# A change to a kernel

A Trainium2 kernel in Tile. Each change is traced through the code before it is run; then its result is given, and at the end why.

## The reference

~~~python
import math
import jax, jax.numpy as jnp
from jax import lax
import numpy as np
D_MODEL = 1024
BATCH = 1
SEQ = 1024
DEPTH = 1
CHUNK = 64
Q_BLOCK = 128
CONV_WIDTH = D_MODEL // 2
CONV_K = 3
DA_HEADS = 4
DA_HEAD_DIM = 64
DA_V_DIM = 2 * DA_HEAD_DIM
DA_QK_WIDTH = 2 * DA_HEADS * DA_HEAD_DIM
DA_V_WIDTH = DA_HEADS * DA_V_DIM
D_FF = 2816
ROPE_THETA = 10000.0
NORM_EPS = 1e-6
LAMBDA_STD = 0.1
IN_SPLITS = [CONV_WIDTH, CONV_WIDTH, CONV_WIDTH, DA_QK_WIDTH, DA_QK_WIDTH, DA_V_WIDTH, D_MODEL, D_MODEL]
IN_WIDTH = sum(IN_SPLITS)
kernel_name = "hybrid_conv_diffattn_macaron_block"
def rms_norm(x, g):
    xf = x.astype(jnp.float32)
    y = xf * lax.rsqrt(jnp.mean(xf * xf, axis=-1, keepdims=True) + NORM_EPS)
    return (y * g.astype(jnp.float32)).astype(x.dtype)
def swiglu(x, w_gate, w_up, w_down):
    return (jax.nn.silu(x @ w_gate) * (x @ w_up)) @ w_down
def rope_tables(seq, dim):
    inv_freq = 1.0 / (ROPE_THETA ** (jnp.arange(0, dim, 2, dtype=jnp.float32) / dim))
    ang = jnp.arange(seq, dtype=jnp.float32)[:, None] * inv_freq[None, :]
    return jnp.cos(ang)[:, None, :], jnp.sin(ang)[:, None, :]
def apply_rope(x, cos, sin):
    xf = x.astype(jnp.float32)
    x1, x2 = jnp.split(xf, 2, axis=-1)
    out = jnp.concatenate([x1 * cos - x2 * sin, x2 * cos + x1 * sin], axis=-1)
    return out.astype(x.dtype)
def short_gated_conv(xc, b_gate, c_gate, conv_w):
    z = c_gate * xc
    rhs = conv_w[:, None, :].astype(z.dtype)
    zc = lax.conv_general_dilated(z, rhs, window_strides=(1,), padding=[(CONV_K - 1, 0)],
                                  dimension_numbers=('NWC', 'WIO', 'NWC'),
                                  feature_group_count=z.shape[-1])
    return b_gate * zc
def diff_attention(q, k, v, lam):
    bsz, seq = q.shape[0], q.shape[1]
    nb = seq // Q_BLOCK
    scale = 1.0 / math.sqrt(DA_HEAD_DIM)
    k_chunk = jnp.arange(seq) // CHUNK
    qb = q.reshape(bsz, nb, Q_BLOCK, 2 * DA_HEADS, DA_HEAD_DIM).transpose(1, 0, 2, 3, 4)
    def block(args):
        q_blk, blk_idx = args
        s = jnp.einsum('bqhd,bkhd->bhqk', q_blk, k).astype(jnp.float32) * scale
        q_chunk = (blk_idx * Q_BLOCK + jnp.arange(Q_BLOCK)) // CHUNK
        mask = k_chunk[None, :] <= q_chunk[:, None]
        s = jnp.where(mask[None, None], s, -jnp.inf)
        p = jax.nn.softmax(s, axis=-1).reshape(bsz, DA_HEADS, 2, Q_BLOCK, seq)
        a = p[:, :, 0] - lam * p[:, :, 1]
        return jnp.einsum('bhqk,bkhe->bqhe', a.astype(v.dtype), v)
    o = lax.map(block, (qb, jnp.arange(nb)))
    return o.transpose(1, 0, 2, 3, 4).reshape(bsz, seq, DA_HEADS, DA_V_DIM)
def setup_inputs(seed: int = 0) -> dict:
    key = jax.random.key(seed)
    ks = jax.random.split(key, 24)
    f32 = jnp.float32
    def w(k, shape, fan_in):
        return jax.random.normal(k, shape, f32) * (fan_in ** -0.5)
    def gain(k, shape):
        return 1.0 + 0.02 * jax.random.normal(k, shape, f32)
    L = DEPTH
    return {
        "x": jax.random.normal(ks[0], (BATCH, SEQ, D_MODEL), f32),
        "norm_ffn1": gain(ks[1], (L, D_MODEL)),
        "ffn1_gate": w(ks[2], (L, D_MODEL, D_FF), D_MODEL),
        "ffn1_up": w(ks[3], (L, D_MODEL, D_FF), D_MODEL),
        "ffn1_down": w(ks[4], (L, D_FF, D_MODEL), D_FF),
        "norm_mix": gain(ks[5], (L, D_MODEL)),
        "w_in": w(ks[6], (L, D_MODEL, IN_WIDTH), D_MODEL),
        "b_gate": 0.01 * jax.random.normal(ks[7], (L, 2 * D_MODEL), f32),
        "conv_w": w(ks[8], (L, CONV_K, CONV_WIDTH), CONV_K),
        "w_conv_out": w(ks[9], (L, CONV_WIDTH, D_MODEL), CONV_WIDTH),
        "lambda_q1": LAMBDA_STD * jax.random.normal(ks[10], (L, DA_HEAD_DIM), f32),
        "lambda_k1": LAMBDA_STD * jax.random.normal(ks[11], (L, DA_HEAD_DIM), f32),
        "lambda_q2": LAMBDA_STD * jax.random.normal(ks[12], (L, DA_HEAD_DIM), f32),
        "lambda_k2": LAMBDA_STD * jax.random.normal(ks[13], (L, DA_HEAD_DIM), f32),
        "subln_g": gain(ks[14], (L, DA_V_DIM)),
        "w_attn_out": w(ks[15], (L, DA_V_WIDTH, D_MODEL), DA_V_WIDTH),
        "w_o": w(ks[16], (L, D_MODEL, D_MODEL), D_MODEL),
        "norm_ffn2": gain(ks[17], (L, D_MODEL)),
        "ffn2_gate": w(ks[18], (L, D_MODEL, D_FF), D_MODEL),
        "ffn2_up": w(ks[19], (L, D_MODEL, D_FF), D_MODEL),
        "ffn2_down": w(ks[20], (L, D_FF, D_MODEL), D_FF),
        "norm_final": gain(ks[21], (D_MODEL,)),
    }
def reference(x, norm_ffn1, ffn1_gate, ffn1_up, ffn1_down, norm_mix, w_in, b_gate, conv_w,
              w_conv_out, lambda_q1, lambda_k1, lambda_q2, lambda_k2, subln_g, w_attn_out, w_o,
              norm_ffn2, ffn2_gate, ffn2_up, ffn2_down, norm_final):
    bsz, seq, _ = x.shape
    cos, sin = rope_tables(seq, DA_HEAD_DIM)
    split_pts = list(np.cumsum(IN_SPLITS)[:-1])
    h = x
    for l in range(DEPTH):
        h = h + 0.5 * swiglu(rms_norm(h, norm_ffn1[l]), ffn1_gate[l], ffn1_up[l], ffn1_down[l])
        u = rms_norm(h, norm_mix[l])
        proj = u @ w_in[l]
        xc, bg, cg, q, k, v, g_conv, g_attn = jnp.split(proj, split_pts, axis=-1)
        y_conv = short_gated_conv(xc, bg, cg, conv_w[l]) @ w_conv_out[l]
        q = apply_rope(q.reshape(bsz, seq, 2 * DA_HEADS, DA_HEAD_DIM), cos, sin)
        k = apply_rope(k.reshape(bsz, seq, 2 * DA_HEADS, DA_HEAD_DIM), cos, sin)
        v = v.reshape(bsz, seq, DA_HEADS, DA_V_DIM)
        lambda_init = 0.8 - 0.6 * math.exp(-0.3 * l)
        lam = (jnp.exp(jnp.sum(lambda_q1[l].astype(jnp.float32) * lambda_k1[l].astype(jnp.float32)))
               - jnp.exp(jnp.sum(lambda_q2[l].astype(jnp.float32) * lambda_k2[l].astype(jnp.float32)))
               + lambda_init)
        o = diff_attention(q, k, v, lam)
        o = rms_norm(o, subln_g[l]) * (1.0 - lambda_init)
        y_attn = o.reshape(bsz, seq, DA_V_WIDTH) @ w_attn_out[l]
        g_conv = jax.nn.sigmoid(g_conv + b_gate[l, :D_MODEL])
        g_attn = jax.nn.sigmoid(g_attn + b_gate[l, D_MODEL:])
        h = h + (g_conv * y_conv + g_attn * y_attn) @ w_o[l]
        h = h + 0.5 * swiglu(rms_norm(h, norm_ffn2[l]), ffn2_gate[l], ffn2_up[l], ffn2_down[l])
    return rms_norm(h, norm_final)
_drawn_inputs = setup_inputs
def setup_inputs(seed=0):
    import zlib
    import numpy as np
    out = dict(_drawn_inputs(seed))
    spreads = {}
    factors = {'norm_ffn1': 4.77,
     'b_gate': 26.346,
     'lambda_q1': 200.0,
     'subln_g': 41.768,
     'norm_ffn2': 21.657,
     'norm_final': 20.915,
     'lambda_q2': 43.28,
     'lambda_k2': 8.0}
    for name, (base, spread) in spreads.items():
        noise = np.random.default_rng([zlib.crc32(name.encode()), seed]).standard_normal(out[name].shape)
        drawn = base * np.exp(spread * noise) if base else spread * noise
        out[name] = __import__('jax').numpy.asarray(drawn.astype(out[name].dtype))
    for name, factor in factors.items():
        out[name] = (out[name] * factor).astype(out[name].dtype)
    return out
~~~

## The kernel

This version passes the check below. Parts that the changes do not touch are left out, as marked.

~~~python
import math
from collections import deque
from contextlib import ExitStack
import numpy as np
import concourse.bass as bass
import concourse.tile as tile
from concourse import mybir
from concourse._compat import with_exitstack
from concourse.masks import make_identity
F32 = mybir.dt.float32
F32R = mybir.dt.float32r
AF = mybir.ActivationFunctionType
ALU = mybir.AluOpType
AX = mybir.AxisListType
P = 128
SEQ = 1024
TH = 512
D = 1024
DFF = 2816
NFP = DFF // 256
NWP = 20
EPS = 1e-6
HEADS = 4
LAM_INIT = 0.8 - 0.6 * math.exp(-0.3 * 0)
NEG_BIG = -1.5e38
C_G1, C_GM, C_G2, C_GF = 0, 8, 16, 24
C_BG = 32
C_CW = 48
C_SUB = 60
C_N = 61
SCHEME = {
# ... lines 32 to 39 left out
ORDER_PAIR = (2, 4, 5, 3, 1, 7, 6)
ORDER_RES = (5, 3, 1, 7, 4, 2, 6)
class Blocks:
    def __init__(self, k, nk):
        self.k, self.nk = k, nk
        self.q = [[None, None], [None, None]]
        self.made = {}
        self.left = {}
    def tiles(self, i):
        k = self.k
        if i not in self.made:
            self.made[i] = (k.t("Q", [P, self.nk, TH], F32R), k.t("Q", [P, self.nk, TH], F32R))
        hi, lo = self.made[i]
        def one(c):
            k.combo(SCHEME[i][1], lambda kk, t: self.q[kk][t][:, c, :], hi[:, c], lo[:, c], k.b_hi_act, k.b_lo_pool, "b")
        return [lambda c=c: one(c) for c in range(self.nk)]
    def plan(self, i):
        if i in self.left or i in self.made:
            return
        self.left[i] = deque()
        def first():
            self.left[i].extend(self.tiles(i))
        self.left[i].append(None)
        def step():
            l = self.left[i]
            if not l:
                return
            if l[0] is None:
                l.popleft()
                first()
            l.popleft()()
        for _ in range(self.nk):
            self.k.bg.append(step)
        self.step = step
    def get(self, i):
        if i not in self.left and i not in self.made:
            self.plan(i)
        l = self.left[i]
        if l and l[0] is None:
            l.popleft()
            l.extend(self.tiles(i))
        while l:
            l.popleft()()
        return self.made[i]
class K:
    BUFS = {"Q": 18, "A": 4, "F": 4, "C": 10, "Sa": 2, "Sb": 2}
    AHEAD = 4
    BG = 4
    HP = 400
# ... lines 89 to 92 left out
    def __init__(self, ctx, tc, io):
        self.tc = tc
        self.nc = tc.nc
        self.io = io
        self.n = 0
        ep = lambda **kw: ctx.enter_context(tc.tile_pool(**kw))
        self.sb = ep(name="sb", bufs=1)
        self.psum = ep(name="psum", bufs=1, space=bass.MemoryType.PSUM)
        self.dram = ep(name="dram", bufs=1, space=bass.MemoryType.DRAM)
        self.acc = {}
        self.queue = deque()
        self.bg = deque()
        self.rot = self.na = 0
        self.half = None
    def t(self, tag, shape, dtype=F32, bufs=None):
        self.n += 1
        return self.sb.tile(shape, dtype, tag=tag, name=f"{tag}_{self.n}", bufs=bufs or self.BUFS.get(tag, 1))
    def C(self, dtype=F32):
        return self.t("C", [P, TH], dtype)
    PS_BUFS = {"ps": 2, "sc": 2, "ot": 1, "at": 1}
    def ps(self, tag="ps"):
        self.n += 1
        w = SEQ if tag == "sc" else TH
        return self.psum.tile([P, w], F32, tag=tag, name=f"{tag}_{self.n}", bufs=self.PS_BUFS[tag])
    def psd(self):
        kind = ("ps", "sc", "half", "at", "ot", "sc", "half", "ps")[self.rot % 8]
        self.rot += 1
        if kind == "half":
            return self.half
        r = self.ps(kind)
        if kind == "sc":
            self.half = r[:, TH:]
            return r[:, :TH]
        return r
    def dt(self, name, shape):
        return self.dram.tile(shape, F32, tag=name, name=name)
    def submit(self, prep, run):
        self.queue.append((run, prep()))
        if len(self.queue) > self.AHEAD:
            self.step()
    def step(self):
        run, a = self.queue.popleft()
        run(a)
    def flush(self):
        while self.queue:
            self.step()
        self.rot, self.half = 0, None
    def background(self, n=None):
        for _ in range(min(len(self.bg), n or self.BG)):
            self.bg.popleft()()
    def share(self, key, frac):
        a = self.acc.get(key, 0.0) + frac
        hit = a >= 1.0 - 1e-9
        self.acc[key] = a - 1.0 if hit else a
        return hit
    def tt(self, out, a, b, op, pool=0.0, key="tt"):
        e = self.nc.gpsimd if self.share(key, pool) else self.nc.vector
        e.tensor_tensor(out, a, b, op)
    def split(self, src, hi, lo, hi_act=1.0, lo_pool=0.0, key="s"):
        if self.share(key + "h", hi_act):
            self.nc.scalar.copy(hi, src)
        else:
            self.nc.vector.tensor_copy(hi, src)
        self.tt(lo, src, hi.bitcast(F32), ALU.subtract, lo_pool, key + "l")
    def combo(self, terms, get, hi, lo, hi_act, lo_pool, key):
        a = get(terms[0][0], terms[0][1])
        if len(terms) == 2:
# ... lines 160 to 165 left out
            if len(a.shape) == 3:
                s = s.rearrange("p (a b) -> p a b", b=a.shape[2])
            self.tt(s, a, b, ALU.add if terms[1][2] > 0 else ALU.subtract, self.add_pool, "add")
            a = s
        self.split(a, hi, lo, hi_act, lo_pool, key)
    def make_a(self, i, get, nk):
        self.na += 1
        o = self.t("AF"[self.na % 2], [P, 2, nk, P], F32R)
        self.combo(SCHEME[i][0], get, o[:, 0], o[:, 1], 1.0, self.lo_pool, "a")
        return o
    def mm3(self, ps, a, b, nk):
        hi, lo = b
        mm = self.nc.tensor.matmul
        for k in range(nk):
            mm(ps, a[:, 0, k], hi[:, k], start=k == 0, stop=False)
            mm(ps, a[:, 0, k], lo[:, k], start=False, stop=False)
            mm(ps, a[:, 1, k], hi[:, k], start=False, stop=k == nk - 1)
    def load_raw(self, src):
        r = self.t("Q", [P, 2, 8, P])
        self.nc.sync.dma_start(r, src)
        return r
    def plain_jobs(self, raws, H, dones, evac):
        made, acc = {}, {}
        def job(x, o, t, kk, n):
            def prep():
                if t == 0:
                    self.na += 1
                    a = made[x, o, kk] = self.t("AF"[self.na % 2], [P, 2, 4, P], F32R)
                    self.split(raws[x][:, o, 4 * kk : 4 * kk + 4, :], a[:, 0], a[:, 1], 1.0, 0.5, "pa")
                return made[x, o, kk]
            def run(a):
                hi, lo = H(kk, t)
                if n == 0:
                    acc[x, o, t] = self.psd()
                ps = acc[x, o, t]
                mm = self.nc.tensor.matmul
                for q in range(4):
                    mm(ps, a[:, 0, q], hi[:, q], start=n == 0 and q == 0, stop=False)
                    mm(ps, a[:, 0, q], lo[:, q], start=False, stop=False)
                    mm(ps, a[:, 1, q], hi[:, q], start=False, stop=n == 1 and q == 3)
                self.background()
                if n == 1:
# ... lines 208 to 210 left out
            return prep, run
        return [job(x, o, t, kk, n) for t in range(2) for n, kk in enumerate((0, 1)) for x in range(len(raws)) for o in range(2)]
    def pair_jobs(self, raw, B, done, order=ORDER_PAIR):
        nc = self.nc
# ... lines 215 to 218 left out
        def job(n, i):
            def prep():
                return self.make_a(i, lambda o, k: raw[:, o, 4 * k : 4 * k + 4, :], 4)
            def run(a):
# ... lines 223 to 228 left out
                for (o, t, s) in SCHEME[i][2]:
                    if (o, t) not in C:
                        C[o, t] = self.C()
                        if s > 0:
                            nc.scalar.copy(C[o, t], ps)
                        else:
                            nc.scalar.mul(C[o, t], ps, -1.0)
                    else:
                        nc.vector.tensor_tensor(C[o, t], C[o, t], ps, ALU.add if s > 0 else ALU.subtract)
                    left[o, t] -= 1
                    if left[o, t] == 0:
                        done(o, t, C[o, t])
            return prep, run
        return [job(n, i) for n, i in enumerate(order)]
    def two(self, a, b, first):
        if first:
            return [a[0], b[0], a[1], b[1]] + a[2:] + b[2:]
        return [x for ab in zip(a, b) for x in ab]
    def res_chunk(self, B, Wq, h, nk, scale, done=None, pre=None):
        nc = self.nc
        last = {}
        for i in ORDER_RES:
            for (o, t, s) in SCHEME[i][2]:
                last[o, t] = i
        def job(n, i, j):
            def prep():
                if n == 0 and j == 0:
                    B.get(i)
                if j == 0 and n + 1 < 7:
                    B.plan(ORDER_RES[n + 1])
                return self.make_a(i, lambda o, k: Wq[o][k][:, :nk, j * P : (j + 1) * P], nk)
            def run(a):
                b = B.get(i)
                ps = self.psd()
                self.mm3(ps, a, b, nk)
                self.background(2 if done is None else None)
                for (o, t, s) in SCHEME[i][2]:
                    hs = h[o][t][:, j, :]
                    nc.vector.scalar_tensor_tensor(hs, ps, scale * s, hs, ALU.mult, ALU.add)
                    if done is not None and last[o, t] == i:
                        done(o, t, j)
            return prep, run
        for n, i in enumerate(ORDER_RES):
            if n == 4 and pre is not None:
                pre()
            for j in range(4):
                self.submit(*job(n, i, j))
    def rstd(self, ps, n, width, light=False):
        nc = self.nc
        y = self.C()[:, :width]
        v = self.C()[:, :width]
        nc.scalar.activation(y, ps, AF.Abs_reciprocal_sqrt, bias=self.eps, scale=1.0 / n)
        nc.vector.tensor_scalar(v, ps, 0.5 / n, 0.5 * EPS, ALU.mult, ALU.add)
        a = self.C()[:, :width]
        if light:
            nc.scalar.activation(a, y, AF.Square)
            nc.gpsimd.tensor_tensor(v, a, v, ALU.mult)
        else:
            nc.vector.tensor_tensor(a, y, y, ALU.mult)
            nc.vector.tensor_tensor(v, a, v, ALU.mult)
        nc.vector.scalar_tensor_tensor(a, v, -1.5, y, ALU.add, ALU.mult)
        return a
    def setup(self):
        nc = self.nc
        self.cst = self.t("cst", [P, C_N])
        nc.sync.dma_start(self.cst, self.io["consts"])
        self.ones = self.t("ones", [P, P])
        nc.vector.memset(self.ones, 1.0)
        self.eps = self.t("eps", [P, 1])
        nc.vector.memset(self.eps, EPS)
        self.ng = self.t("ng", [P, 32])
        nc.vector.tensor_scalar(self.ng, self.cst[:, 0:32], -1.0, None, ALU.mult)
    def ffn_loads(self, wg, wu):
        return [self.load_raw(wg[0]), self.load_raw(wu[0])]
    def ffn_in(self, raws, B, wg, wu, gd, plain=None):
        nc = self.nc
        for j in range(NFP):
            rg, ru = raws
            G = {}
            def gate_done(o, t, c, G=G):
                G[o, t] = c
                nc.scalar.activation(c, c, AF.Silu)
            def up_done(o, t, c, G=G, j=j):
                g = G[o, t]
                self.tt(g, g, c, ALU.mult, 0.75, "gu")
                nc.sync.dma_start(gd[o][t][:, j, :], g)
            if j == 0 and plain is not None:
                jobs = self.plain_jobs((rg, ru), plain[0], (gate_done, up_done), plain[1])
            else:
                jobs = self.two(self.pair_jobs(rg, B, gate_done), self.pair_jobs(ru, B, up_done), False)
            for n, (p, r) in enumerate(jobs):
                if n == 2 and j + 1 < NFP:
                    raws = [self.load_raw(wg[j + 1]), self.load_raw(wu[j + 1])]
                self.submit(p, r)
    CH = ((0, 4), (4, 8), (8, 11))
    def ffn_out(self, hsrc, gd, wd, done, pre=None):
        nc = self.nc
        h = [[None, None], [None, None]]
        for c, (j0, j1) in enumerate(self.CH):
            nk = j1 - j0
            B = Blocks(self, nk)
            Wq = [[None, None], [None, None]]
            for i in ORDER_RES:
                for (k, t, s) in SCHEME[i][1]:
                    if B.q[k][t] is None:
                        B.q[k][t] = self.t("Q", [P, nk, TH])
                        nc.sync.dma_start(B.q[k][t], gd[k][t][:, j0:j1, :])
                for (o, k, s) in SCHEME[i][0]:
                    if Wq[o][k] is None:
                        Wq[o][k] = self.t("Q", [P, nk, TH])
                        nc.sync.dma_start(Wq[o][k], wd[k, o, :, j0:j1, :])
                for (o, t, s) in SCHEME[i][2]:
                    if h[o][t] is None:
                        h[o][t] = self.t("Q", [P, 4, TH])
                        nc.sync.dma_start(h[o][t], hsrc[o][t])
            if c == len(self.CH) - 1:
                done.h = h
                self.res_chunk(B, Wq, h, nk, 0.5, done, pre)
            else:
                self.res_chunk(B, Wq, h, nk, 0.5)
    def load_h(self, src):
        h = [[None, None], [None, None]]
        for t in range(2):
            for o in range(2):
                h[o][t] = self.t("Q", [P, 4, TH])
                self.nc.sync.dma_start(h[o][t], src[o][t])
        return h
class Finish:
    def __init__(self, k, gcol, spill):
        self.k, self.gcol, self.spill = k, gcol, spill
        self.h = None
        self.st, self.cnt = {}, {0: 0, 1: 0}
        self.B = Blocks(k, 4)
    def __call__(self, o, t, j):
        k, nc = self.k, self.k.nc
        src = self.h[o][t][:, j, :]
        sq = k.C()
        nc.scalar.activation(sq, src, AF.Square)
        if t not in self.st:
            self.st[t] = sq
        else:
            k.tt(self.st[t], self.st[t], sq, ALU.add)
        if self.B.q[o][t] is None:
            self.B.q[o][t] = k.t("Q", [P, 4, TH])
        c = self.gcol + 4 * o + j
        nc.scalar.activation(self.B.q[o][t][:, j, :], src, AF.Copy, scale=k.ng[:, c : c + 1])
        if self.spill is not None and j == 3:
            nc.sync.dma_start(self.spill[o][t], self.h[o][t])
        self.cnt[t] += 1
        if self.cnt[t] == 8:
            k.bg.append(lambda: self.scale(t))
            for a in range(2):
                for b in range(4):
                    k.bg.append(lambda a=a, b=b: self.apply(t, a, b))
            self.after(t)
    def scale(self, t):
        k = self.k
        ps = k.psd()
        with k.tc.high_priority(offset=k.HP):
            k.nc.tensor.matmul(ps, k.ones, self.st[t], start=True, stop=True)
            self.r = k.rstd(ps, D, TH)
    def apply(self, t, a, b):
        u = self.B.q[a][t][:, b, :]
        with self.k.tc.high_priority(offset=self.k.HP):
            self.k.tt(u, u, self.r, ALU.mult, 0.35, "u")
    def after(self, t):
        for i in (2, 4) if t == 0 else (5,):
            self.B.plan(i)
class Start:
    def __init__(self, k, x, wg, wu):
        nc = k.nc
        self.k = k
        self.h = [[k.t("Q", [P, 4, TH]) for _ in range(2)] for _ in range(2)]
        self.raws = [k.t("Q", [P, 2, 8, P]) for _ in range(2)]
        self.r, self.s = {}, {}
        self.B = Blocks(k, 4)
        self.B.q = self.h
        for t in range(2):
            for o in range(2):
                for j in (0, 2):
                    nc.sync.dma_start(self.h[o][t][:, j : j + 2], x[o][t][:, j : j + 2])
                    if t == 0:
                        q = 4 * o + 0
                        if j == 0:
                            nc.sync.dma_start(self.raws[0][:, 0, q : q + 4], wg[:, 0, q : q + 4])
                if t == 0:
                    nc.sync.dma_start(self.raws[0][:, 1, q : q + 4], wg[:, 1, q : q + 4])
                    nc.sync.dma_start(self.raws[1][:, :, q : q + 4], wu[:, :, q : q + 4])
    def gain(self, o, j):
        return self.k.ng[:, C_G1 + 4 * o + j : C_G1 + 4 * o + j + 1]
    def operand(self, o, t):
        k, nc = self.k, self.k.nc
        if (o, t) not in self.s:
            hi, lo = self.s[o, t] = k.t("Q", [P, 4, TH], F32R), k.t("Q", [P, 4, TH], F32R)
            for j in range(4):
                src = self.h[o][t][:, j]
                nc.scalar.activation(hi[:, j], src, AF.Copy, scale=self.gain(o, j))
                nc.vector.scalar_tensor_tensor(lo[:, j], src, self.gain(o, j), hi[:, j].bitcast(F32), ALU.mult, ALU.subtract)
            if o == 1:
                self.norm(t)
        return self.s[o, t]
    def norm(self, t):
        k, nc = self.k, self.k.nc
        st = {}
        def square(o, j):
            sq = k.C()
            nc.scalar.activation(sq, self.h[o][t][:, j], AF.Square)
            if not st:
                st[0] = sq
            else:
                k.tt(st[0], st[0], sq, ALU.add, 1.0, "st")
        for o in range(2):
            for j in range(4):
                square(o, j)
        ps = k.psd()
        nc.tensor.matmul(ps, k.ones, st[0], start=True, stop=True)
        self.r[t] = k.rstd(ps, D, TH)
        def apply(o, j):
            u = self.h[o][t][:, j]
            nc.vector.scalar_tensor_tensor(u, u, self.gain(o, j), self.r[t], ALU.mult, ALU.mult)
        for o in range(2):
            for j in range(4):
                k.bg.append(lambda o=o, j=j: apply(o, j))
        for i in (2, 4) if t == 0 else (5,):
            self.B.plan(i)
    def evac(self, c, ps, t):
        self.k.nc.vector.tensor_tensor(c, ps, self.r[t], ALU.mult)
class FinishMix(Finish):
    def __init__(self, k, gcol, spill):
        super().__init__(k, gcol, spill)
        self.ud = {x: k.dt(f"ud{x[0]}{x[1]}", [P, 4, TH]) for x in ((0, 1), (1, 0))}
    def apply(self, t, a, b):
        super().apply(t, a, b)
        if a != t:
            self.k.nc.sync.dma_start(self.ud[a, t][:, b, :], self.B.q[a][t][:, b, :])
class FinishOut(Finish):
    def apply(self, t, a, b):
        super().apply(t, a, b)
        self.k.nc.sync.dma_start(self.k.io["out"][a, t, :, b, :], self.B.q[a][t][:, b, :])
    def after(self, t):
        pass
class Mixer:
    def __init__(self, k):
        self.k = k
        d = k.dt
        self.qk = {(w, p): d(f"qk{w}{p}", [4, 64, SEQ]) for w in "qk" for p in range(2)}
        self.vd = [d(f"vd{h}", [P, SEQ]) for h in range(HEADS)]
        self.yd = [[d(f"yd{a}{t}", [P, 2, TH]) for t in range(2)] for a in range(2)]
        self.od = [[d(f"od{a}{t}", [P, 2, TH]) for t in range(2)] for a in range(2)]
        self.gd = [[d(f"gd{w}{j}", [P, 4, TH]) for j in range(4)] for w in range(2)]
        self.zd = [d(f"zd{j}", [P, SEQ]) for j in range(4)]
    def constants(self):
        k, nc = self.k, self.k.nc
        self.ident = k.t("ident", [P, P])
        make_identity(nc, self.ident)
        mm = k.C()
        nc.gpsimd.memset(mm[:, 0:192], 0.0)
        nc.gpsimd.memset(mm[0:1, 0:64], 1.0)
        nc.gpsimd.memset(mm[0:1, 128:192], NEG_BIG)
        self.mask = k.t("msk", [P, 192], F32R)
        nc.vector.tensor_copy(self.mask, mm[:, 0:192])
        lam = k.C()
        lv = k.C()[:, 0:256]
        nc.sync.dma_start(lv, k.io["lambdas"])
        nc.vector.tensor_tensor(lam[:, 0:64], lv[:, 0:64], lv[:, 64:128], ALU.mult)
        nc.vector.tensor_tensor(lam[:, 64:128], lv[:, 128:192], lv[:, 192:256], ALU.mult)
        ls = k.t("lams", [P, 4])
        nc.vector.tensor_reduce(ls[:, 0:2], lam[:, 0:128].rearrange("p (a b) -> p a b", b=64), AX.X, ALU.add)
        nc.scalar.activation(ls[:, 2:4], ls[:, 0:2], AF.Exp)
        self.nlam = k.t("nlam", [P, 1])
        nc.vector.tensor_tensor(self.nlam, ls[:, 3:4], ls[:, 2:3], ALU.subtract)
        nc.vector.tensor_scalar(self.nlam, self.nlam, LAM_INIT, None, ALU.subtract)
        self.gsub = k.t("gsub", [P, 1])
        nc.vector.tensor_scalar(self.gsub, k.cst[:, C_SUB : C_SUB + 1], -(1.0 - LAM_INIT), None, ALU.mult)
    def rope_done(self, which, p):
        k, nc = self.k, self.k.nc
        X = {}
        def done(o, t, c):
            X[o, t] = c
            if (1 - o, t) not in X:
                return
            x1, x2 = X[0, t], X[1, t]
            cos, sin = self.cs[:, 0, t * TH : (t + 1) * TH], self.cs[:, 1, t * TH : (t + 1) * TH]
            b, d = k.C(), k.C()
            tt = lambda *a: k.tt(*a, 0.5, "rope")
            tt(b, x2, sin, ALU.mult)
            tt(d, x1, sin, ALU.mult)
            tt(x1, x1, cos, ALU.mult)
            tt(x2, x2, cos, ALU.mult)
            tt(x1, x1, b, ALU.subtract)
            tt(x2, x2, d, ALU.add)
            dst = self.qk[which, p]
            for hh, x in ((0, x1), (1, x2)):
                for c4 in range(4):
                    nc.sync.dma_start(dst[c4, 32 * hh : 32 * hh + 32, t * TH : (t + 1) * TH], x[32 * c4 : 32 * c4 + 32, :])
        return done
    def v_done(self, p):
        def done(o, t, c):
            self.k.nc.sync.dma_start(self.vd[2 * p + o][:, t * TH : (t + 1) * TH], c)
        return done
    def conv_done(self, j):
        k, nc = self.k, self.k.nc
        X, Z = {}, {}
        def done(o, t, c):
            X[o, t] = c
            if (1 - o, t) not in X:
                return
            z = Z[t] = k.t("C", [P, TH + 2])
            k.tt(z[:, 2:], X[1, t], X[0, t], ALU.mult, 1.0, "z")
            if len(Z) < 2:
                return
            nc.gpsimd.memset(Z[0][:, 0:2], 0.0)
            nc.vector.tensor_copy(Z[1][:, 0:2], Z[0][:, TH:])
            w = lambda a: k.cst[:, C_CW + 3 * j + a : C_CW + 3 * j + a + 1]
            for th in range(2):
                zc, z = X[0, th], Z[th]
                nc.scalar.mul(zc, z[:, 2:], w(2))
                nc.vector.scalar_tensor_tensor(zc, z[:, 1 : TH + 1], w(1), zc, ALU.mult, ALU.add)
                nc.vector.scalar_tensor_tensor(zc, z[:, 0:TH], w(0), zc, ALU.mult, ALU.add)
                nc.sync.dma_start(self.zd[j][:, th * TH : (th + 1) * TH], zc)
        return done
    def bg_done(self, jp):
        k, nc = self.k, self.k.nc
        def done(o, t, c):
            zc = k.C()
            nc.sync.dma_start(zc, self.zd[2 * jp + o][:, t * TH : (t + 1) * TH])
            k.tt(c, c, zc, ALU.mult, 1.0, "bg")
            nc.sync.dma_start(self.yd[jp][t][:, o, :], c)
        return done
    def gate_bias(self, w, j, o):
        c = C_BG + 8 * w + j + 4 * o
        return self.k.cst[:, c : c + 1]
    def gate_done(self, w, j):
        k, nc = self.k, self.k.nc
        def done(o, t, c):
            if w == 0:
                nc.scalar.activation(c, c, AF.Sigmoid, bias=self.gate_bias(w, j, o))
            nc.sync.dma_start(self.gd[w][j][:, 2 * o + t, :], c)
        return done
    PAIRS = ([("k", 0), ("q", 0), ("v", 0), ("k", 1), ("q", 1), ("v", 1)]
             + [("c", 0), ("c", 1), ("b", 0), ("c", 2), ("c", 3), ("b", 1)]
             + [("g", 0, j) for j in range(4)] + [("g", 1, j) for j in range(4)])
    def loads(self):
        k = self.k
        r = [k.load_raw(k.io["w_in"][0]), k.load_raw(k.io["w_in"][1])]
        self.cs = k.t("Q", [P, 2, SEQ])
        k.nc.sync.dma_start(self.cs, k.io["rope"])
        return r
    def jobs(self, idx, raw, B):
        pr = self.PAIRS[idx]
        done = {"k": lambda: self.rope_done("k", pr[1]), "q": lambda: self.rope_done("q", pr[1]),
                "v": lambda: self.v_done(pr[1]), "c": lambda: self.conv_done(pr[1]),
                "b": lambda: self.bg_done(pr[1]), "g": lambda: self.gate_done(pr[1], pr[2])}[pr[0]]()
        return self.k.pair_jobs(raw, B, done)
    def head(self, h):
        k, nc = self.k, self.k.nc
        p, c0 = h // 2, 2 * (h % 2)
        kst = k.t("Q", [P, 2, SEQ], F32R)
        v = k.t("Q", [P, 2, 8, P], F32R)
        self.kv[h] = (kst, v)
        for s in range(2):
            kds = []
            for a in range(2):
                kd = k.C()
                for r in range(2):
                    nc.sync.dma_start(kd[64 * r : 64 * r + 64, :], self.qk["k", p][c0 + s][:, a * TH : (a + 1) * TH])
                kds.append(kd)
            yield
            for a, kd in enumerate(kds):
                ks = kst[:, s, a * TH : (a + 1) * TH]
                nc.scalar.copy(ks, kd)
                nc.gpsimd.tensor_tensor(ks[64:128], kd[64:128], ks[64:128].bitcast(F32), ALU.subtract)
                yield
        vraws = []
        for a in range(2):
            vraws.append(k.C())
            nc.sync.dma_start(vraws[a], self.vd[h][:, a * TH : (a + 1) * TH])
        yield
        for a, vraw in enumerate(vraws):
            tp = k.ps("at")
            for b in range(4):
                nc.tensor.transpose(tp[:, b * P : (b + 1) * P], vraw[:, b * P : (b + 1) * P], self.ident)
            src = tp.rearrange("p (b n) -> p b n", n=P)
            k.split(src, v[:, 0, 4 * a : 4 * a + 4], v[:, 1, 4 * a : 4 * a + 4], 1.0, 0.0, "v")
            yield
    def load_q(self, h, qp):
        k, nc = self.k, self.k.nc
        p, c0 = h // 2, 2 * (h % 2)
        qraw = k.t("C", [P, 2, 256])
        for r in range(2):
            nc.sync.dma_start(qraw[64 * r : 64 * r + 64], self.qk["q", p][c0 : c0 + 2, :, qp * 256 : (qp + 1) * 256].rearrange("s f n -> f s n"))
        qs = self.qs[h, qp] = k.t("A", [P, 2, 2, 256], F32R)
        yield
        nc.scalar.copy(qs[:, 0], qraw)
        nc.gpsimd.tensor_tensor(qs[:, 1], qraw, qs[:, 0].bitcast(F32), ALU.subtract)
    def score(self, h, qp, qb, s):
        k, nc = self.k, self.k.nc
        qs, kst = self.qs[h, qp], self.kv[h][0]
        n = (2 * qp + qb + 1) * P
        sc = k.ps("sc")
        for a in range(0, n, TH):
            w = min(TH, n - a)
            for hl in range(2):
                nc.tensor.matmul(sc[:, a : a + w], qs[:, hl, s, qb * P : (qb + 1) * P], kst[:, s, a : a + w],
                                 start=hl == 0, stop=hl == 1 and a + w < n)
        nc.tensor.matmul(sc[:, n - 64 : n], self.mask[:, 0:128], self.mask[:, 128:192], start=False, stop=True)
        self.sc[h, qp, qb, s] = sc[:, :n]
    def peak(self, h, qp, qb, s):
        k, nc = self.k, self.k.nc
        sc = self.sc[h, qp, qb, s]
        if s == 0:
            self.e[h, qp, qb] = k.t("Q", [P, 2, SEQ]), k.t("sm", [P, 8], bufs=4)
        sm = self.e[h, qp, qb][1]
        nc.vector.tensor_reduce(sm[:, s : s + 1], sc, AX.X, ALU.max)
    def expo(self, h, qp, qb, s):
        k, nc = self.k, self.k.nc
        sc = self.sc.pop((h, qp, qb, s))
        e, sm = self.e[h, qp, qb]
        nc.scalar.mul(sm[:, 2 + s : 3 + s], sm[:, s : s + 1], -0.125)
        nc.scalar.activation(e[:, s, : sc.shape[1]], sc, AF.Exp, bias=sm[:, 2 + s : 3 + s], scale=0.125, accum_out=sm[:, 4 + s : 5 + s])
    def combine(self, h, qp, qb):
        k, nc = self.k, self.k.nc
        e, sm = self.e[h, qp, qb]
        n = (2 * qp + qb + 1) * P
        nc.vector.reciprocal(sm[:, 6:8], sm[:, 4:6])
        nc.vector.tensor_tensor(sm[:, 7:8], sm[:, 7:8], self.nlam, ALU.mult)
        nc.gpsimd.tensor_scalar(e[:, 0, :n], e[:, 0, :n], sm[:, 6:7], 1.0, ALU.mult, ALU.mult)
        nc.vector.scalar_tensor_tensor(e[:, 0, :n], e[:, 1, :n], sm[:, 7:8], e[:, 0, :n], ALU.mult, ALU.add)
    def turn(self, h, qp, i):
        k, nc = self.k, self.k.nc
        if i > qp:
            return
        tp = k.ps("at").rearrange("p (b q n) -> p b q n", b=2, q=2)
        for b in range(2):
            for qb in range(2):
                if not (i == qp and b == 1 and qb == 0):
                    e = self.e[h, qp, qb][0]
                    nc.tensor.transpose(tp[:, b, qb], e[:, 0, (2 * i + b) * P : (2 * i + b + 1) * P], self.ident)
        self.tp[h, qp, i] = tp
    def turned(self, h, qp, i):
# ... lines 669 to 672 left out
        at = self.at[h, qp, i] = k.t("A", [P, 2, 2, 2, P], F32R)
        if i == qp:
            for b in range(2):
                k.split(tp[:, b, b:], at[:, 0, b, b:], at[:, 1, b, b:], 1.0, 0.0, "at")
            for qb in range(2):
                self.e.pop((h, qp, qb))
        else:
            k.split(tp, at[:, 0], at[:, 1], 1.0, 0.0, "at")
    def av(self, h, qp, i):
# ... lines 682 to 684 left out
        at = self.at.pop((h, qp, i))
# ... lines 686 to 689 left out
        for b in range(2):
            f = 1 if i == qp and b == 1 else 0
            for m, (x, y) in enumerate(((0, 0), (0, 1), (1, 0))):
                nc.tensor.matmul(ot[:, f * P :], v[:, x, 2 * i + b], at[:, y, b, f:].rearrange("p q n -> p (q n)"),
                                 start=i == 0 and b == 0 and m == 0, stop=i == qp and b == 1 and m == 2)
    def result(self, h, qp):
        k, nc = self.k, self.k.nc
        osb = k.C()[:, :256]
        nc.scalar.activation(osb, self.ot.pop((h, qp)), AF.Copy)
        q0 = (qp % 2) * 256
        nc.sync.dma_start(self.od[h // 2][qp // 2][:, h % 2, q0 : q0 + 256], osb)
    def attend(self, fill, late):
        self.tp, self.at, self.ot = {}, {}, {}
        units = [(h, qp) for h in range(HEADS) for qp in (range(4) if h % 2 == 0 else range(3, -1, -1))]
        for _ in self.head(0):
            pass
        for _ in self.load_q(*units[0]):
# ... lines 707 to 710 left out
        for n in range(len(units) + 2):
            u = units[n] if n < len(units) else None
            p = units[n - 1] if 0 < n <= len(units) else None
            on = lambda f, x, *a: f(*x, *a) if x is not None else None
            ql = self.load_q(*units[n + 1]) if n + 1 < len(units) else empty
            if n % 4 == 1 and n // 4 + 1 < HEADS:
                nxt = self.head(n // 4 + 1)
            next(nxt, None)
# ... lines 719 to 741 left out
            on(self.expo, u, 1, 0)
            if p is not None and p[1] > 0:
                self.av(*p, 0)
            fill()
# ... lines 746 to 751 left out
            on(self.expo, u, 1, 1)
            if p is not None and p[1] > 1:
                self.av(*p, 1)
            fill()
            on(self.turn, p, 3)
            on(self.turned, p, 3)
            if p is not None and p[1] > 2:
                self.av(*p, 2)
            on(self.combine, u, 1)
# ... lines 761 to 764 left out
    def plain(self, idxs, f):
        k, nc = self.k, self.k.nc
        H = {(0, 0): f.B.get(2), (1, 1): f.B.get(5)}
# ... lines 768 to 776 left out
        def weights(i, o):
            if i not in raw:
                raw[i] = k.load_raw(k.io["w_in"][i])
            r = []
            for kk in range(2):
                a = k.t("F", [P, 2, 4, P], F32R)
                k.split(raw[i][:, o, 4 * kk : 4 * kk + 4, :], a[:, 0], a[:, 1], 1.0, 0.5, "pw")
                r.append(a)
            return r
# ... lines 786 to 788 left out
        for n, (i, o) in enumerate(todo):
            a = ws
            _, w, j = self.PAIRS[i]
            for t in range(2):
                ps = k.ps()
                c = 0
                for kk in range(2) if t == 0 else (1, 0):
                    hi, lo = H[kk, t]
                    for q in range(4):
                        for x, y in ((0, hi), (0, lo), (1, hi)):
                            nc.tensor.matmul(ps, a[kk][:, x, q], y[:, q], start=c == 0, stop=c == 23)
                            c += 1
                        if q == 1 and late is not None:
                            late()
                            late = None
                        if q % 2:
                            yield
                def late(ps=ps, o=o, t=t, w=w, j=j):
                    g = k.C()
                    nc.scalar.copy(g, ps)
                    nc.sync.dma_start(self.gd[w][j][:, 2 * o + t, :], g)
                if t == 0 and n + 1 < len(todo):
                    ws = weights(*todo[n + 1])
                if t == 1 and o == 0 and i + 1 in idxs:
                    raw[i + 1] = k.load_raw(k.io["w_in"][i + 1])
        late()
    def split_y(self, src):
        k = self.k
        r = k.t("Q", [P, 2, 2, TH], F32R)
        for j in range(2):
            k.split(src[:, j], r[:, 0, j], r[:, 1, j], 0.7, 0.4, "y")
        return r
    def merge(self, w, yq, wsrc, m):
        k, nc = self.k, self.k.nc
        def weights(j, o):
            raw = k.t("C", [P, 4, P])
            nc.sync.dma_start(raw, wsrc[j][:, o])
            a = k.t("F", [P, 2, 4, P], F32R)
            k.split(raw, a[:, 0], a[:, 1], 1.0, 0.5, "ma")
            return a
        def gates(j, o, t):
            g = k.C()
            nc.sync.dma_start(g, self.gd[w][j][:, 2 * o + t, :])
            if w == 1:
                nc.scalar.activation(g, g, AF.Sigmoid, bias=self.gate_bias(w, j, o))
            return g
        todo = [(j, o) for j in range(4) for o in range(2)]
        G = 2
        ws = {x: weights(*x) for x in todo[:G]}
        for n in range(0, len(todo), G):
            for t in range(2):
                for i, (j, o) in enumerate(todo[n : n + G]):
                    g = gates(j, o, t)
                    a = ws[j, o] if t == 0 else ws.pop((j, o))
                    ps = k.ps()
                    c = 0
                    for kk in range(4):
                        if c == 6:
                            yield
                        b = yq[kk // 2][t]
                        for x, y in ((0, 0), (0, 1), (1, 0)):
                            nc.tensor.matmul(ps, a[:, x, kk], b[:, y, kk % 2], start=c == 0, stop=c == 11)
                            c += 1
                    if t == 1 and n + G < len(todo):
                        ws[todo[n + G + i]] = weights(*todo[n + G + i])
                    ms = m[o][t][:, j]
                    if w == 0:
                        nc.scalar.copy(ms, ps)
                        nc.gpsimd.tensor_tensor(ms, ms, g, ALU.mult)
                    else:
                        nc.vector.tensor_tensor(g, ps, g, ALU.mult)
                        k.tt(ms, ms, g, ALU.add, 0.5, "ms")
                    yield
    NPLAIN = 4
    def run(self, raws, f, load_h, done, pre):
        k, nc, io = self.k, self.k.nc, self.k.io
        B = f.B
        self.constants()
        self.kv, self.qs, self.e, self.sc = {}, {}, {}, {}
        raws = list(raws)
        ns = NWP - self.NPLAIN
        def project(jobs):
            for n, (p, r) in enumerate(jobs):
                if n == 2 and len(raws) < ns:
                    raws.append(k.load_raw(io["w_in"][len(raws)]))
                k.submit(p, r)
        project(k.two(self.jobs(0, raws[0], B), self.jobs(1, raws[1], B), True))
        for idx in range(2, ns):
            project(self.jobs(idx, raws[idx], B))
        k.flush()
        ET = mybir.EngineType
        with k.tc.manual_schedule(engines={ET.PE, ET.DVE, ET.Activation, ET.Pool}):
            m = [[k.t("Q", [P, 4, TH]) for t in range(2)] for a_ in range(2)]
            yq = [[None, None], [None, None]]
            def values():
                for t in range(2):
                    for a in range(2):
                        yq[a][t] = k.t("Q", [P, 2, 2, TH], F32R)
                        y = [k.C(), k.C()]
                        for j in range(2):
                            nc.sync.dma_start(y[j], self.yd[a][t][:, j])
                        yield
                        for j in range(2):
                            k.split(y[j], yq[a][t][:, 0, j], yq[a][t][:, 1, j], 1.0, 1.0, "y")
            oq = [[None, None], [None, None]]
            def normed():
                for t in (1, 0):
# ... lines 896 to 902 left out
                    for x, y in ys.items():
                        sq = k.C()
                        nc.scalar.activation(sq, y, AF.Square)
                        pss[x] = k.psd()
                        nc.tensor.matmul(pss[x], k.ones, sq, start=True, stop=True)
                        yield
                    for (a, j), y in ys.items():
                        r = k.rstd(pss[a, j], P, TH, True)
                        nc.vector.scalar_tensor_tensor(y, y, self.gsub, r, ALU.mult, ALU.mult)
                        k.split(y, oq[a][t][:, 0, j], oq[a][t][:, 1, j], 1.0, 0.0, "oq")
                        yield
            def filling():
                yield from self.plain(range(ns, NWP), f)
                for _ in late:
                    pass
                yield from self.merge(0, yq, io["w_conv_out"], m)
# ... lines 919 to 923 left out
        for _ in normed():
            next(fill, None)
            next(fill, None)
        for _ in fill:
            pass
        for _ in self.merge(1, oq, io["w_attn_out"], m):
            pass
        W = [[None, None], [None, None]]
        for o in range(2):
            for kk in range(2):
                W[o][kk] = k.t("Q", [P, 4, TH])
                nc.sync.dma_start(W[o][kk], io["w_o"][kk, o])
        done.h = load_h()
        Bm = Blocks(k, 4)
# ... lines 938 to 940 left out
def block_kernel(ctx, tc, io):
# ... lines 942 to 946 left out
    xq = [[io["x"][o, t] for t in range(2)] for o in range(2)]
    raws = {}
    k.setup()
    f = Start(k, xq, io["ffn1_gate"][0], io["ffn1_up"][0])
    k.ffn_in(f.raws, f.B, io["ffn1_gate"], io["ffn1_up"], g1d, (f.operand, f.evac))
    f = FinishMix(k, C_GM, h1d)
    mix = Mixer(k)
    k.ffn_out(xq, g1d, io["ffn1_down"], f, lambda: raws.update(m=mix.loads()))
    f2 = Finish(k, C_G2, h2d)
    mix.run(raws["m"], f, lambda: k.load_h(h1d), f2,
            lambda: raws.update(f2=k.ffn_loads(io["ffn2_gate"], io["ffn2_up"])))
    k.ffn_in(raws["f2"], f2.B, io["ffn2_gate"], io["ffn2_up"], g2d)
    f = FinishOut(k, C_GF, None)
    k.ffn_out(h2d, g2d, io["ffn2_down"], f)
    k.flush()
    k.background(100)
def _pairs(w, cols):
    kt = w.shape[0] // P
    a = w.reshape(kt, P, -1, P)[:, :, cols]
    a = a.reshape(kt, P, len(cols) // 2, 2, P)
    return np.ascontiguousarray(a.transpose(2, 1, 3, 0, 4))
def _quads(w):
    kt = w.shape[0] // P
    a = w.reshape(2, kt // 2, P, 2, TH)
    return np.ascontiguousarray(a.transpose(0, 3, 2, 1, 4))
def _cols(v):
    return v.reshape(-1, P).T
def _rope():
    p = (10000.0 ** (np.arange(0, 64, 2) / 64.0)).astype(np.float32)
    inv = np.float32(1.0) / p
    ang = (np.arange(SEQ, dtype=np.float32)[:, None] * inv[None, :]).astype(np.float64)
    cos, sin = np.cos(ang).astype(np.float32), np.sin(ang).astype(np.float32)
    return np.stack([np.tile(cos.T, (4, 1)), np.tile(sin.T, (4, 1))], axis=1)
def _w_in(w):
    c = {"xc": 0, "bg": 512, "cg": 1024, "q": 1536, "k": 2048, "v": 2560, "gc": 3072, "ga": 4096}
    tiles = []
    for kind, *r in Mixer.PAIRS:
# ... lines 984 to 990 left out
        elif kind == "b":
            tiles += [c["bg"] + (2 * r[0] + o) * P + np.arange(P) for o in range(2)]
        else:
            tiles += [c["gc" if r[0] == 0 else "ga"] + (r[1] + 4 * o) * P + np.arange(P) for o in range(2)]
    return _pairs(w[:, np.concatenate(tiles)], list(range(2 * NWP)))
def kernel(**inputs):
# ... lines 997 to 1001 left out
    def down(w):
        return _quads(w.reshape(NFP, 2, P, D).transpose(1, 0, 2, 3).reshape(DFF, D))
# ... lines 1004 to 1024 left out
    arrays = {n: np.ascontiguousarray(a, dtype=np.float32) for n, a in arrays.items()}
    nc = bacc.Bacc("TRN2", target_bir_lowering=False, num_devices=1)
    io = {n: nc.dram_tensor(f"in_{n}", a.shape, F32, kind="ExternalInput").ap() for n, a in arrays.items()}
    io["out"] = nc.dram_tensor("out_0", (2, 2, P, 4, TH), F32, kind="ExternalOutput").ap()
    with tile.TileContext(nc, schedule_with_timeline_sim=True) as tc:
        block_kernel(tc, io)
    r = run_bass_kernel_spmd(nc, [{f"in_{n}": a for n, a in arrays.items()}], core_ids=[0])
# ... lines 1032 to 1035 left out
~~~

## The check

Each version is built for the chip and then run in the instruction-level simulator with its race detector on. The run must end, and the outputs must be finite and agree with the reference within bounds. A version can fail by a data race, a semaphore race, a deadlock, NaN or inf, wrong values, a read of memory that it has not written, or a refusal by the build. The simulator fills memory that was never written with NaN and refuses most reads of bytes that still belong to an earlier tile. Tile gives a tile its slot at its first write; tiles of one tag take their slots in the order in which the code first writes them, while other ready work may be reordered; a deadlock over slots is found when the kernel is built.

## Change 1, to the kernel above

~~~diff
--- before.py
+++ after.py
@@ -414,18 +414,22 @@
                 if t == 0:
                     nc.sync.dma_start(self.raws[0][:, 1, q : q + 4], wg[:, 1, q : q + 4])
                     nc.sync.dma_start(self.raws[1][:, :, q : q + 4], wu[:, :, q : q + 4])
-    def gain(self, o, j):
-        return self.k.ng[:, C_G1 + 4 * o + j : C_G1 + 4 * o + j + 1]
+        self.operand(0, 0)
+    def gain(self, o, j, neg=False):
+        c = C_G1 + 4 * o + j
+        return (self.k.ng if neg else self.k.cst)[:, c : c + 1]
     def operand(self, o, t):
         k, nc = self.k, self.k.nc
+        if o == 0 and t == 1:
+            self.norm(1)
         if (o, t) not in self.s:
             hi, lo = self.s[o, t] = k.t("Q", [P, 4, TH], F32R), k.t("Q", [P, 4, TH], F32R)
             for j in range(4):
                 src = self.h[o][t][:, j]
                 nc.scalar.activation(hi[:, j], src, AF.Copy, scale=self.gain(o, j))
                 nc.vector.scalar_tensor_tensor(lo[:, j], src, self.gain(o, j), hi[:, j].bitcast(F32), ALU.mult, ALU.subtract)
-            if o == 1:
-                self.norm(t)
+            if (o, t) == (1, 0):
+                self.norm(0)
         return self.s[o, t]
     def norm(self, t):
         k, nc = self.k, self.k.nc
@@ -445,14 +449,14 @@
         self.r[t] = k.rstd(ps, D, TH)
         def apply(o, j):
             u = self.h[o][t][:, j]
-            nc.vector.scalar_tensor_tensor(u, u, self.gain(o, j), self.r[t], ALU.mult, ALU.mult)
+            nc.vector.scalar_tensor_tensor(u, u, self.gain(o, j, True), self.r[t], ALU.mult, ALU.mult)
         for o in range(2):
             for j in range(4):
                 k.bg.append(lambda o=o, j=j: apply(o, j))
         for i in (2, 4) if t == 0 else (5,):
             self.B.plan(i)
     def evac(self, c, ps, t):
-        self.k.nc.vector.tensor_tensor(c, ps, self.r[t], ALU.mult)
+        self.k.nc.vector.scalar_tensor_tensor(c, ps, -1.0, self.r[t], ALU.mult, ALU.mult)
 class FinishMix(Finish):
     def __init__(self, k, gcol, spill):
         super().__init__(k, gcol, spill)
~~~

### Trace

1. The hunks in order:
   - `Start.__init__` ends with a new `self.operand(0, 0)`, which takes two tag "Q" tiles earlier than before.
   - `gain` gets `neg=False` and reads `k.cst` (`+g`) by default, or `k.ng` (`-g`) when asked.
   - `operand` calls `self.norm(1)` at its top when `(o, t) == (0, 1)`, and `norm(0)` inside the guard for `(1, 0)`. `norm` touches tag "C" tiles, one `psd()` tile, `self.r[t]`, `self.h[*][t]` and the `bg` queue.
   - `apply` uses the negative gain.
   - `evac` becomes a `scalar_tensor_tensor` of `ps`, -1.0 and `r`.

2. Early `operand(0, 0)`: do its inputs exist? `k.setup()` runs before `Start(...)`, so `cst` is loaded. `self.s`, `self.B` and `self.h` are set in the constructor before the call. `h[0][0]` is filled by the DMAs for j = 0 and j = 2, two columns each, issued above. `(0, 0)` triggers no norm. The tiles are written before they are read, so this hunk closes.

3. Signs. `rstd` ends with `(v - 1.5) * y`, which is about `-rstd`.
   - Before, `ps` carried `-g*h` and `evac` multiplied by the negative `r`, giving plus.
   - Now `ps` carries `+g*h`, and `-1.0 * r` is positive, giving plus again.
   - `apply` has `h * (-g) * r`, plus as before.
   
   The sign change is consistent. The column `C_G1 + 4*o + j` is 0..7, inside both `cst` (61 columns) and `ng` (32 columns).

4. Operand legality of `evac`: VectorE takes one PSUM tensor `ps` and one SBUF tensor `r`, with an immediate between them. The Trainium skill's PSUM page allows VectorE at most one tensor input from PSUM, and there is exactly one. Legal.

5. How often does `norm(1)` run? In `plain_jobs`, each `run` begins with `hi, lo = H(kk, t)`, and `H` is `f.operand`. The list runs over t, then (n, kk), then x, then o. The 16 jobs are:
   - jobs 1-4: t=0, kk=0
   - jobs 5-8: t=0, kk=1
   - jobs 9-12: t=1, kk=0
   - jobs 13-16: t=1, kk=1
   
   Jobs 9, 10, 11 and 12 each call `operand(0, 1)`. The line `if o == 0 and t == 1: self.norm(1)` stands above `if (o, t) not in self.s`, so nothing limits it to the first call. It runs four times, appending 8 `apply` entries each time, or 32 in all. Eight were meant.

6. `bg` by hand, with `BG = 4` popped per job by `self.background()`.
   - Job 5 calls `norm(0)`: 8 applies, then `plan(2)` and `plan(4)` with 4 steps each, making 16 entries.
   - Jobs 5-8 pop all 16, and the queue is empty.
   - Job 9 calls `norm(1)`: 8 applies and 4 steps of `plan(5)`, making 12. `s[0, 1]` is then built from the raw `h[0][1]`, which is still correct. Four applies for o=0 are popped, so `h[0][1]` is now `g*rstd*h`.
   - Job 10 calls `norm(1)` again. The squares read the already scaled `h[0][1]` together with the raw `h[1][1]`. `self.r[1]` is replaced by the statistic of that mixture. `plan(5)` returns early because 5 is in `left`. Eight applies are added. The four o=1 applies are popped and read the new `self.r[1]`, since the lambda looks it up when called.
   - Job 11: a third norm, eight more applies, and the 4 steps of block 5 are popped.
   - Job 12: a fourth norm, eight more. Four applies are popped and scale `h[0][1]` a second time.

7. Could the repeats be harmless because a guard elsewhere skips them? `apply` writes `u` in place from `u`. `norm` has no memo and assigns `self.r[t]` unconditionally. `bg` entries are never dropped: `background` pops and runs them. No printed line closes it.

8. Separately, what does `operand(1, 1)` read at job 13? It builds hi and lo from `self.h[1][1]`, which the o=1 applies of job 10 have already overwritten. The product is `g * (g * rstd' * h)` instead of `g * h`. In the old code the norm followed the o=1 split, so the split saw raw data. Even one early norm would pop all eight applies in jobs 9-10, before job 13. Tile orders these accesses as the code writes them, so the wrong value arrives on every schedule, without a race.

9. The accumulators for t=1 then hold correct partial sums for kk=0 plus wrongly scaled ones for kk=1, and `evac` multiplies by an `r[1]` computed from rescaled data. The exact evacuation lines of `plain_jobs` are left out. However, `evac` reads `self.r[t]`, and the matmuls feeding it are printed.

10. Could PSUM slots block first? From `rot` = 5, norms and accumulators alternate: sc, half, ps, ps, sc, half, at, ot.
    - The third "sc" needs the first one's slot, whose halves held t=0 accumulators finished at jobs 5-8.
    - The third "ps", the second "at" and the second "ot" likewise follow finished users.
    
    No slot waits on a later instruction.

11. "C" has 10 slots. Each norm makes 8 squares, `y`, `v` and `a`. All squares but `st[0]` are free after their add, and `st[0]` is free after the matmul. Each superseded `r` is last read before the next norm, so no cycle forms.

12. "Q" has 18 slots: 4 h + 2 raws + 2 + 2 loads + 2 + 4 block tiles + 2 for `s[0,1]` = 18. Block 5, then `s[1,1]`, can reuse the first raws and `s[0,0]`, whose last readers are the preps of jobs 5-8 and the matmuls of job 4. These close.

13. Can the damage become infinite? Gains are near 4.77, and each recomputed `r` is a reciprocal root mean square with `EPS`. A few repeated scalings of order-one numbers stay finite. Softmax subtracts its maximum, and later norms rescale. Finite is the expected form.

14. Weighing: the certain fault is `norm(1)` placed outside the guard and before the o=1 split, so `h[*][1]` is rescaled repeatedly, `s[1, 1]` is built from scaled data and `r[1]` is wrong. The first FFN is therefore wrong for tokens 512-1023, at a size comparable to the signal. No build refusal, deadlock or unwritten read was found ahead of it. The forecast is finite wrong values.

Verdict before the run: it gives wrong values (chance of passing: 2 in 100).

### Result

The version gave wrong values.

~~~text
output 0 (1, 1024, 1024): relative error 9.988e-01 (under 2e-2 is asked for); farthest at (0, 554, 831): -47.315242767333984 for 70.71957397460938
~~~

## Trying a fix

Steps 5, 6 and 8 found it. The relative error 9.988e-01, farthest at token 554, fits a first FFN spoiled for t=1. The repair must supply one `norm(1)`, and an `s[1, 1]` split from `h[1][1]` before any `apply` runs; guarding the norm alone is too little.

~~~diff
--- before.py
+++ after.py
@@ -421,7 +421,7 @@
     def operand(self, o, t):
         k, nc = self.k, self.k.nc
-        if o == 0 and t == 1:
-            self.norm(1)
         if (o, t) not in self.s:
+            if (o, t) == (0, 1):
+                self.norm(1)
             hi, lo = self.s[o, t] = k.t("Q", [P, 4, TH], F32R), k.t("Q", [P, 4, TH], F32R)
             for j in range(4):
@@ -431,4 +431,6 @@
             if (o, t) == (1, 0):
                 self.norm(0)
+            elif (o, t) == (0, 1):
+                self.operand(1, 1)
         return self.s[o, t]
     def norm(self, t):
~~~

Job 9 now runs `norm(1)` once and builds both t=1 splits before its `background()`, so every split reads raw data and `r[1]` is right. Jobs 9-11 drain the 12 entries. `s[1, 1]` comes four jobs earlier and exceeds the 18 "Q" slots by two, but the first raws and `s[0, 0]` have no later readers. The "C" and PSUM orders show no cycle. Passing is likely; a slot miscount is the remaining risk. Chance of passing: 90 in 100.

The patched version passed the check.

The run confirms that the patched version builds, ends without a race and agrees with the reference; it was not run on a chip. The patch cures the fault: `norm(1)` runs once, and `s[1, 1]` is split before any `apply` for t=1 is popped. It keeps the early `operand(0, 0)`, the new signs and the early norm, at the price of the `s[1, 1]` split standing before job 9's matmuls. Neither edit was tested alone.

## Why change 1 failed

The deciding rule comes from the code: a step that rewrites its input in place must be issued once, after the last reader of the raw data. Before the change, `if o == 1: self.norm(t)` stood inside the guard, after the o=1 split, which gave both halves of the rule. The arithmetic follows from program order, so a chip would compute wrong values too (not run).

The trace in hindsight. The forecast was right, and by the real cause. Step 5 decided it by placing the call outside the guard and counting four calls; step 6 followed the queue, and its counts (16 entries, then 12, then pops of 4) recount correctly. Step 8 found the second fault, and the patched version mends it by calling `self.operand(1, 1)` inside the guard. The first result settles the doubts of steps 10 to 13: no slot deadlock or non-finite value came first. Step 9 rests partly on left-out evacuation lines. Step 14's range, tokens 512-1023, is fitted by token 554, but `SCHEME` is left out, so whether inconsistent block operands also reach the t=0 half stays open.

To carry over. When a call with side effects, such as an in-place scaling or queued work, moves relative to a memo guard, count how often the getter is called, and check that every reader of the raw data is issued before the rewrite is popped.
